# A change to a kernel

A Trainium2 kernel in raw Bass. Each change is traced through the code before it is run; then its result is given, and at the end why.

## The inputs

From the reference program:

~~~python
D_MODEL = 1024
BATCH = 1
SEQ = 1024
DEPTH = 1
DEC_BATCH = 8
DEC_SEQ = 1
PAST_LEN = 4096
PAGE_SIZE = 128
MEM_LEN = 256
CONV_CH = 512
CONV_WIDTH = 31
SWA_HEADS = 8
SWA_KV_HEADS = 2
SWA_GROUP = SWA_HEADS // SWA_KV_HEADS
SWA_HEAD_DIM = 64
WINDOW = 128
BLOCK = WINDOW
SWA_SCALE = SWA_HEAD_DIM ** -0.5
MEM_HEADS = 4
MEM_HEAD_DIM = 128
MEM_SCALE = MEM_HEAD_DIM ** -0.5
REL_BUCKETS = 32
REL_MAX_DIST = 128
PEER_HEADS = 8
PEER_N_KEYS = 128
PEER_N_EXPERTS = PEER_N_KEYS * PEER_N_KEYS
PEER_DK = 128
PEER_DK_HALF = PEER_DK // 2
PEER_TOPK = 16
PEER_BLOCK = 128
N_BRANCH = 3
EPS = 1e-6
NEG_INF = -1e30
W_GLU = 2 * CONV_CH
W_Q = SWA_HEADS * SWA_HEAD_DIM
W_KV = SWA_KV_HEADS * SWA_HEAD_DIM
W_QM = MEM_HEADS * MEM_HEAD_DIM
W_GATE = N_BRANCH * D_MODEL
IN_COLS = W_GLU + W_Q + 2 * W_KV + W_QM + W_GATE
IN_SPLITS = (W_GLU, W_GLU + W_Q, W_GLU + W_Q + W_KV, W_GLU + W_Q + 2 * W_KV, W_GLU + W_Q + 2 * W_KV + W_QM)
~~~

The reference program's inputs, by name, type and shape:

~~~text
x_prompt: float32 [1, 1024, 1024]
x_sample: float32 [8, 1, 1024]
cache_conv: float32 [1, 8, 30, 512]
cache_swa_k: float32 [1, 8, 128, 2, 64]
cache_swa_v: float32 [1, 8, 128, 2, 64]
cache_mem_k: float32 [1, 8, 256, 4, 128]
cache_mem_v: float32 [1, 8, 256, 4, 128]
mem_prompt: float32 [1, 256, 1024]
rel_bias_table: float32 [32, 8]
norm1_g: float32 [1, 1024]
w_in: float32 [1, 1024, 5376]
conv_dw_w: float32 [1, 31, 512]
conv_dw_b: float32 [1, 512]
conv_ln_g: float32 [1, 512]
conv_ln_b: float32 [1, 512]
w_conv_out: float32 [1, 512, 1024]
swa_sinks: float32 [1, 8]
w_swa_out: float32 [1, 512, 1024]
mem_norm_g: float32 [1, 1024]
w_mem_kv: float32 [1, 1024, 1024]
w_mem_out: float32 [1, 512, 1024]
w_out: float32 [1, 1024, 1024]
norm2_g: float32 [1, 1024]
peer_w_q: float32 [1, 1024, 1024]
peer_keys: float32 [1, 8, 2, 128, 64]
peer_w_down: float32 [1, 16384, 1024]
peer_w_up: float32 [1, 16384, 1024]
final_norm_g: float32 [1024]
~~~

## The kernel

This version passes the check below. Parts that the changes do not touch are left out, as marked.

~~~python
from contextlib import ExitStack
import concourse.bass as bass
from concourse import mybir
import math
import numpy as np
ALU = mybir.AluOpType
ACT = mybir.ActivationFunctionType
AX = mybir.AxisListType
F32 = mybir.dt.float32
U32 = mybir.dt.uint32
P = 128
D = 1024
SEQ = 1024
NB = 8
T = SEQ + NB
KD = D // P
NT = SEQ // P
# ... lines 18 to 26 left out
MSCALE = 128 ** -0.5
# ... lines 28 to 30 left out
HEADS = 8
TOPK = 16
SLOTS = HEADS * TOPK
NKEYS = 128
LOW = -3.0e38
CHUNKS = [("b", 0), ("a", 0), ("b", 1), ("a", 1), ("b", 2), ("a", 2), ("b", 3), ("a", 3), ("k", 0), ("v", 0)] + \
         [("q", c) for c in range(4)] + [("qm", c) for c in range(4)] + [("mem", c) for c in range(8)]
WRING = 6
# ... lines 39 to 44 stand in the diff
                 y_prompt, y_sample, conv_p, k_p, v_p, mk_p, mv_p, conv_s, k_s, v_s):
    scratch_line = nc.dram_tensor("scratch_line", (HEADS, LINE), F32, kind="Internal").ap()
    scratch_vs = nc.dram_tensor("scratch_vs", (NB, P), F32, kind="Internal").ap()
    scratch_x1 = nc.dram_tensor("scratch_x1", (T, D), F32, kind="Internal").ap()
    scratch_xb = nc.dram_tensor("scratch_xb", (NB, D), F32, kind="Internal").ap()
    scratch_sc = nc.dram_tensor("scratch_sc", (NB * HEADS, 2 * NKEYS), F32, kind="Internal").ap()
    scratch_ids = nc.dram_tensor("scratch_ids", (NB, SLOTS), U32, kind="Internal").ap()
    scratch_gate = nc.dram_tensor("scratch_gate", (NB, SLOTS), F32, kind="Internal").ap()
    with ExitStack() as ctx:
        arena = ctx.enter_context(nc.sbuf_tensor("arena", [P, 52100], F32))
        consts = ctx.enter_context(nc.sbuf_tensor("constants", [P, 1000], F32))
# ... lines 56 to 66 left out
        ident = consts[:, 0:128]
# ... lines 68 to 88 left out
        MG = 32768
# ... lines 90 to 95 left out
        def wait_loop(eng, sem, value):
            if isinstance(value, int) and value <= 0:
                return
            eng.wait_ge(sem, value)
            if not isinstance(value, int):
                eng.sem_inc(passed, 1)
        stores = sem("stores")
        n_stores = [0]
        def store(eng, dst, src):
            n_stores[0] += 16
            eng.dma_start(dst, src).then_inc(stores, 16)
# ... lines 107 to 126 left out
        with nc.Block() as block:
            @block.sync
            def _(sp):
# ... lines 130 to 145 left out
            def _(pool):
                pool.memset(ident, 0.0).then_inc(initialised, 1)
# ... lines 148 to 152 left out
                pool.affine_select(out=ident, in_=ident, compare_op=ALU.not_equal, fill=1.0, base=0,
# ... lines 154 to 158 left out
            def _(act):
# ... lines 160 to 167 left out
                act.activation(std.rearrange("p (g n) -> p g n", g=3), groups(0), ACT.Sqrt, bias=eps,
                               scale=1.0 / D).then_inc(std_ready, 1)
                act.activation(stdm, psum[:, 3, 0:MEM], ACT.Sqrt, bias=eps, scale=1.0 / D).then_inc(std_ready, 1)
                for i, (kind, c) in enumerate(CHUNKS):
                    if kind == "a":
                        continue
                    act.wait_ge(chunk_done, i + 1)
                    src = groups(i % 2)
                    if kind == "b":
# ... lines 177 to 182 left out
                        continue
                    if kind == "k":
                        act.activation(kN[:, 0, :], psum[:, 6, 0:P], ACT.Copy)
                        act.activation(kN[0:NB, 1, :], psum[0:NB, 6, P:2 * P], ACT.Copy)
                        dst = kT[:, P:P + T].rearrange("p (g n) -> p g n", g=3)
                    elif kind == "v":
                        for b in range(2):
                            act.activation(vN[:, 1 + 4 * b:5 + 4 * b, :],
                                           psum[:, 3 * (i % 2) + b, :].rearrange("p (t n) -> p t n", n=P), ACT.Copy)
# ... lines 192 to 196 left out
                    act.activation(dst, src, ACT.Copy).then_inc(set_free[i % 2], 1)
            @block.tensor
            def _(pe):
# ... lines 200 to 210 left out
                for i, (kind, c) in enumerate(CHUNKS):
# ... lines 212 to 216 left out
                    for k in range(KD):
                        if i == 0:
                            pe.wait_ge(h_ready, k + 1)
                        first, last = k == 0, k == KD - 1
                        if kind in ("a", "b", "k", "q", "qm"):
                            for g in range(3):
                                mm = pe.matmul(psum[:, s + g, 0:GC], w[:, k, :], hT[:, k, g * GC:(g + 1) * GC],
                                               start=first, stop=last)
# ... lines 225 to 249 left out
            def _(dve):
# ... lines 251 to 257 left out
                for k in range(KD):
                    dve.scalar_tensor_tensor(out=hT[:, k, :], in0=hT[:, k, :], scalar=g1s[:, k:k + 1], in1=std,
                                             op0=ALU.mult, op1=ALU.mult).then_inc(h_ready, 1)
                link(dve.reciprocal(stdm, stdm))
                for k in range(KD):
                    dve.scalar_tensor_tensor(out=mT[:, k, :], in0=mT[:, k, :], scalar=gms[:, k:k + 1], in1=stdm,
                                             op0=ALU.mult, op1=ALU.mult).then_inc(h_ready, 1)
# ... lines 265 to 273 left out
                for c in range(NC):
                    acc = yT[:, c, 0:SEQ]
# ... lines 276 to 297 left out
        with nc.Block() as block:
            @block.tensor
            def _(pe):
# ... lines 301 to 317 left out
            def _(dve):
                for g in range(3):
                    dve.wait_ge(lsum, g + 1)
                    for c in range(NC):
                        y = yT[:, c, g * GC:(g + 1) * GC]
                        dve.scalar_tensor_tensor(out=y, in0=psum[:, g, 0:GC], scalar=-1.0 / CH, in1=y,
                                                 op0=ALU.mult, op1=ALU.add).then_inc(lcent, 1)
                dve.wait_ge(lcent, 3 * NC)
                for g in range(3):
# ... lines 327 to 329 left out
                    for c in range(NC):
                        y = yT[:, c, g * GC:(g + 1) * GC]
                        dve.tensor_tensor(y, y, lnstd[:, g, :], ALU.mult).then_inc(lnorm, 1)
            @block.scalar
            def _(act):
# ... lines 335 to 354 left out
            def _(sp):
# ... lines 356 to 442 left out
        with nc.Block() as block:
            @block.sync
            def _(sp):
# ... lines 446 to 479 left out
            def _(pool):
# ... lines 481 to 500 left out
            def _(pe):
# ... lines 502 to 623 left out
            def _(dve):
# ... lines 625 to 631 left out
                for s in range(NU + 1):
# ... lines 633 to 638 left out
                    if s < NU:
# ... lines 640 to 645 left out
                        if kind == "swa":
# ... lines 647 to 652 left out
                            dve.tensor_scalar(nm[:, b], mx[:, b], -1.0, None, ALU.mult).then_inc(pre_done, 1)
                        else:
                            link(dve.tensor_reduce(mx[:, b], S, AX.X, ALU.max))
                            dve.tensor_scalar(nm[:, b], mx[:, b], -MSCALE, None, ALU.mult).then_inc(pre_done, 1)
# ... lines 657 to 674 left out
                dve.tensor_scalar(nms[0:32], mxs[0:32], -1.0, None, ALU.mult).then_inc(smax, 1)
                dve.wait_ge(kr_used, NB)
                link(dve.tensor_reduce(mxm[0:32], psum[0:32, 2, 0:MEM], AX.X, ALU.max))
                dve.tensor_scalar(nmm[0:32], mxm[0:32], -MSCALE, None, ALU.mult).then_inc(smax, 1)
# ... lines 679 to 684 left out
                dve.tensor_scalar(psm[0:32], psm[0:32], rdm[0:32], None, ALU.mult).then_inc(snorm, 1)
            @block.scalar
            def _(act):
# ... lines 688 to 697 left out
                act.activation(bias, turned_back, ACT.Copy).then_inc(bias_ready, 1)
                act.activation(bias0[:, :, P:2 * P], turned_back[:, :, P:2 * P], ACT.Copy).then_inc(bias_ready, 1)
                for s in range(NU + 2):
# ... lines 701 to 705 left out
                    if s < NU:
# ... lines 707 to 712 left out
                        for i in range(4):
                            src = prob[:, b, i, :] if kind == "swa" else S[:, i, :]
                            ins = act.activation(prob[:, b, i, :], src, ACT.Exp, bias=nm[:, b, i:i + 1],
                                                 scale=1.0 if kind == "swa" else MSCALE,
# ... lines 717 to 726 left out
                    if s >= 2:
# ... lines 728 to 736 left out
                        act.activation(dst, src, ACT.Copy).then_inc(o_done, 1)
# ... lines 738 to 747 left out
                act.activation(pst, psum[:, 4, 0:64].rearrange("p (j r) -> p j r", j=2), ACT.Copy).then_inc(scopy, 1)
# ... lines 749 to 778 left out
        with nc.Block() as block:
            @block.sync
            def _(sp):
# ... lines 782 to 787 left out
            def _(pe):
                for i, (m, br, g) in enumerate(pairs):
# ... lines 790 to 794 left out
                    first, n = groups3[g]
# ... lines 796 to 804 left out
            def _(act):
# ... lines 806 to 813 left out
            def _(dve):
# ... lines 815 to 836 left out
        xb = at(0, NT, D)
# ... lines 838 to 841 left out
        x1cur = at(21504, D)
        gfb = at(22528, D)
        ybuf = at(23552, D)
# ... lines 845 to 862 left out
        idD = at(E1 + 1920, SLOTS).bitcast(U32)
        idU = at(E1 + 2048, SLOTS).bitcast(U32)
# ... lines 865 to 867 left out
        coef = at(E1 + 2560, SLOTS)
        gel = at(E1 + 2688, SLOTS)
        diag = at(E1 + 2816, 4, P)
# ... lines 871 to 878 left out
        rowU = at(MG + DRING * D, URING, D)
# ... lines 880 to 894 left out
        xb_done = sem("xb_done")
# ... lines 896 to 898 left out
        xT_done = sem("xb_turned")
        xT_copied = sem("xb_turned_copied")
        pq_done = sem("peer_q_done")
        pq_copied = sem("peer_q_copied")
        sc_done = sem("peer_scores_done")
        sc_copied = sem("peer_scores_copied")
        smp_out = sem("sample_rows_out")
        sel = sem("select_step")
        sel_exp = sem("select_exp")
        xcur_here = sem("block_x_copied")
        ids_ready = sem("expert_lists_ready")
        gD = [sem(f"down_rows_here{i}") for i in range(DRING)]
        gU = [sem(f"up_rows_here{i}") for i in range(URING)]
        dot_done = sem("dots_done")
        gelu1 = sem("gelu_first_half")
        gelu2 = sem("gelu_second_half")
        coef1 = sem("coefficients_first_half")
        coef2 = sem("coefficients_second_half")
        gates_moved = sem("gates_moved")
        diag_ready = sem("diagonal_ready")
        up_done = sem("up_products_done")
        x1_here = sem("x1_here")
        y_sum = sem("y_summed")
        y_sq = sem("y_squared")
        y_std = sem("y_std")
        y_rec = sem("y_reciprocal")
        y_ready = sem("y_ready")
        y_out = sem("y_out")
# ... lines 927 to 929 left out
        def turn_x(pe, src, r):
            for k in range(KD):
                mm = pe.transpose(psum[:, 4 + k // 4, (k % 4) * P:(k % 4) * P + r], src[:, k * P:(k + 1) * P],
                                  ident[0:r, 0:r])
            mm.then_inc(xT_done, 1)
        def query_head(pe, h, r):
            for k in range(KD):
                mm = pe.matmul(psum[:, 6 + h // 4, (h % 4) * P:(h % 4) * P + r], wq[:, k, h * P:(h + 1) * P],
                               xbT[:, k, 0:r], start=(k == 0), stop=(k == KD - 1))
            if h == HEADS - 1:
                mm.then_inc(pq_done, 1)
        def score_keys(pe, r):
            for h in range(HEADS):
                mm = pe.matmul(psum[0:r, 4 + h // 2, (h % 2) * 256:(h % 2) * 256 + 256], pqT[:, h, 0:r],
                               keys[:, h, :], start=True, stop=True)
            mm.then_inc(sc_done, 1)
        def copy_xT(act, r):
            act.activation(xbT[:, :, 0:r], psum[:, 4:6, :].rearrange("p b (k n) -> p (b k) n", n=P)[:, :, 0:r],
                           ACT.Copy).then_inc(xT_copied, 1)
        def copy_q(act, r):
            act.activation(pqT[:, :, 0:r], psum[:, 6:8, :].rearrange("p b (k n) -> p (b k) n", n=P)[:, :, 0:r],
                           ACT.Copy).then_inc(pq_copied, 1)
        def copy_scores(act, dst, r):
            act.activation(dst[0:r].rearrange("p (b h) n -> p b (h n)", b=4), psum[0:r, 4:8, :], ACT.Copy)\
               .then_inc(sc_copied, 1)
        scur_heads = scur.rearrange("p h c n -> p h (c n)")
# ... lines 956 to 963 left out
        def select_head_ids(link, p, svh, sih, sfh, bh, cih, ijh, ijfh, pk, idh):
# ... lines 965 to 982 left out
            link(dve.tensor_tensor(o2, o1, sfh.unsqueeze(2).broadcast_to(full), ALU.mult))
            link(dve.tensor_reduce(pk, o2, AX.X, ALU.add))
            link(dve.scalar_tensor_tensor(out=idh, in0=pk[:, 0, :], scalar=float(NKEYS), in1=pk[:, 1, :],
                                          op0=ALU.mult, op1=ALU.add))
        def linker(dve, first):
            k = [0]
            def link(ins):
                k[0] += 1
                ins.then_inc(sel, 1)
                wait_loop(dve, sel, first + k[0])
# ... lines 993 to 1001 left out
        def gates_norm(link):
            link(nc.vector.tensor_reduce(hsum, gateN, AX.X, ALU.add))
            link(nc.vector.reciprocal(hrec, hsum))
            link(nc.vector.tensor_tensor(gateN, gateN, hrec.unsqueeze(2).broadcast_to(gate_full), ALU.mult))
        HALF = SLOTS // 2
        with nc.Block() as block:
            @block.sync
            def _(sp):
                for i, (k0, k1) in enumerate(WO_SLICES):
                    sp.dma_start(wo[:, k0:k1, :], w_o[:, k0:k1, :]).then_inc(wo_here[i], 16)
                sp.dma_start(g2b, bass.AP(tensor=g2.tensor, offset=g2.offset, ap=[[0, P], [1, D]])).then_inc(g2_here, 16)
                for n in range(NT + 1):
                    if n >= 2 and n < NT:
                        sp.wait_ge(x1_out[n % 2], 16 * (n // 2))
                        sp.wait_ge(xb_done, n - 1)
# ... lines 1017 to 1025 left out
                    if 1 <= n:
                        sp.wait_ge(x1_done, n)
                        sp.dma_start(scratch_x1[(n - 1) * P:n * P, :], xin[:, (n - 1) % 2, :])\
                          .then_inc(x1_out[(n - 1) % 2], 16)
                sp.wait_ge(x1_done, NT + 1)
                sp.dma_start(scratch_x1[SEQ:T, :], x1s[0:NB, :]).then_inc(x1_out[0], 16)
                sp.wait_ge(xb_done, NT + 1)
# ... lines 1033 to 1037 left out
            def _(pool):
                pool.memset(keys, 0.0).then_inc(key_zero, 1)
                pool.wait_ge(sel, 24 * HEADS // 2)
                pool.tensor_copy(idD[:, :HALF], idN[:, :HALF]).then_inc(ids_ready, 1)
                pool.wait_ge(ids_ready, 1)
                for j in range(HALF):
                    if j < DRING:
                        pool.wait_ge(o_mm, j + 1)
                    else:
                        pool.wait_ge(dot_done, j - DRING + 1)
                    pool.indirect_dma_start(rowD[:, j % DRING, :], None, w_down,
                                            bass.IndirectOffsetOnAxis(ap=idD[:, j:j + 1], axis=0))\
                        .then_inc(gD[j % DRING], 16)
                pool.wait_ge(sel, 24 * HEADS)
                pool.tensor_copy(idD[:, HALF:], idN[:, HALF:]).then_inc(ids_ready, 1)
            @block.tensor
            def _(pe):
                for n in range(NT + 1):
# ... lines 1056 to 1058 left out
                    for k in range(KD):
                        if n == 0:
                            for i, (k0, _) in enumerate(WO_SLICES):
# ... lines 1062 to 1068 left out
                    if n == 1:
                        pe.wait_ge(xb_done, 1)
                        turn_x(pe, xb[:, 0, :], P)
                        pe.wait_ge(wq_here, 48)
                        pe.wait_ge(xT_copied, 1)
                        for h in range(HEADS):
# ... lines 1075 to 1080 stand in the diff
                def residual_and_norm(n):
                    r = tile_rows(n)
                    x1 = xin[:, n % 2, :] if n < NT else x1s[0:NB, :]
                    dst = xb[:, n, :] if n < NT else xbs[0:NB, :]
# ... lines 1085 to 1091 left out
                    dve.scalar_tensor_tensor(out=dst, in0=x1, scalar=st2[0:r, n:n + 1], in1=g2b[0:r, :],
                                             op0=ALU.mult, op1=ALU.mult).then_inc(xb_done, 1)
                def dots_of_block_0(first, last):
                    for j in range(first, last):
                        dve.wait_ge(gD[j % DRING], (j // DRING + 1) * 16)
                        dve.tensor_tensor_reduce(rowD[:, j % DRING, :], rowD[:, j % DRING, :], xcur, 1.0, 0.0,
                                                 ALU.mult, ALU.add, dots[:, j:j + 1]).then_inc(dot_done, 1)
# ... lines 1099 to 1101 left out
                dve.wait_ge(sc_copied, 1)
# ... lines 1103 to 1116 left out
                dots_of_block_0(done[-1], HALF)
# ... lines 1118 to 1121 left out
            def _(act):
                act.wait_ge(initialised, 5)
                for n in range(NT + 1):
                    r = tile_rows(n)
                    x1 = xin[:, n % 2, :] if n < NT else x1s[0:NB, :]
                    dst = xb[:, n, :] if n < NT else xbs[0:NB, :]
# ... lines 1128 to 1131 left out
                    act.activation(s_, s_, ACT.Sqrt, bias=eps[0:r], scale=1.0 / D).then_inc(x1_std, 1)
                    if n == 1:
                        act.wait_ge(xb_done, 1)
                        act.activation(xcur, xb[:, 0, :], ACT.Copy).then_inc(xcur_here, 1)
                        act.wait_ge(xT_done, 1)
                        copy_xT(act, P)
                        act.wait_ge(pq_done, 1)
# ... lines 1139 to 1144 stand in the diff
        ssc = at(G0, 2, NKEYS)
        ids_s = at(G0 + 256, TOPK).bitcast(U32)
        gate_s = at(G0 + 272, TOPK)
# ... lines 1148 to 1152 left out
        acc = at(G0 + 4096, D)
# ... lines 1154 to 1162 left out
        SAMPLE_DOWN = (NT * SLOTS // DRING + 1) * 16
# ... lines 1164 to 1167 left out
        smask = sem("sample_mask")
        up_dve = sem("up_products_of_dve")
        sup = sem("sample_up")
# ... lines 1171 to 1195 stand in the diff
                    body(it)
                with eng.Fori(3, NT - 1) as it:
                    body(it)
                body(NT - 1)
                body(NT)
# ... lines 1201 to 1235 stand in the diff
                            pool.indirect_dma_start(rowD[:, j % DRING, :], None, w_down,
                                                    bass.IndirectOffsetOnAxis(ap=idD[:, j:j + 1], axis=0))\
                                .then_inc(gD[j % DRING], 16)
                        if last and j == 8:
                            pool.wait_ge(lists_in, 32)
                            for b in range(NB):
                                pool.indirect_dma_start(rowD[:, b, :], None, w_down,
                                                        bass.IndirectOffsetOnAxis(ap=idcols[:, b:b + 1], axis=0))\
                                    .then_inc(gD[b], 16)
                        if last and j == 36:
                            for b in range(NB):
                                pool.wait_ge(sdot, b + 1)
                                pool.indirect_dma_start(rowD[:, b, :], None, w_up,
                                                        bass.IndirectOffsetOnAxis(ap=idcols[:, b:b + 1], axis=0))\
                                    .then_inc(gD[b], 16)
                pool.memset(cmask, 0.0).then_inc(smask, 1)
                pool.wait_ge(ids_ready, 2)
# ... lines 1253 to 1269 stand in the diff
                    wait_loop(dve, gelu2, it)
                    dve.tensor_tensor(coef[:, HALF:], gel[:, HALF:], gateD[:, HALF:], ALU.mult).then_inc(coef2, 1)
                    wait_loop(dve, coef2, it)
                    if kind(it)[0]:
                        dve.tensor_copy(gateD, gateN.rearrange("p h k -> p (h k)")).then_inc(gates_moved, 1)
                def step(it):
                    down, up, select, _, write = kind(it)
                    link = linker(dve, (it + 1) * SEL_OPS) if select else None
                    samples_chosen = isinstance(it, int) and it + 1 == NT
                    at_keys, at_ids, at_gates, at_gates_norm = AT_KEYS, AT_IDS, AT_GATES, AT_GATES_NORM
# ... lines 1280 to 1291 stand in the diff
                            norm_out(it)
                        if select and j in at_keys:
                            if at_keys[j] == 0:
                                wait_loop(dve, sc_copied, it + 2)
                            block_keys(link, at_keys[j])
                        if select and j in at_ids:
                            if at_ids[j] == 0 and up:
                                wait_loop(dve, ids_ready, it * 4)
                            if at_ids[j] == HEADS // 2:
                                wait_loop(dve, ids_ready, it * 4 + 2)
                            block_ids(link, at_ids[j])
                        if j == AT_COEF1:
                            wait_loop(dve, gelu1, it + 1)
                            wait_loop(dve, gates_moved, it + 1)
                            dve.tensor_tensor(coef[:, :HALF], gel[:, :HALF], gateD[:, :HALF], ALU.mult)\
                               .then_inc(coef1, 1)
                        if select and j == at_gates:
                            gates_shift(link)
                        if select and j == at_gates_norm:
# ... lines 1311 to 1319 left out
                        if samples_chosen and j == 96:
# ... lines 1321 to 1323 left out
                            link2(dve.tensor_scalar(gg, gg, hrec[0:R2, 0:1], None, ALU.mult))
                        if begun(it, j):
                            continue
                        if j == 0:
                            wait_loop(dve, xcur_here, it + 1)
                        wait_loop(dve, gD[j % DRING], (it * (SLOTS // DRING) + j // DRING + 1) * 16)
                        dve.tensor_tensor_reduce(rowD[:, j % DRING, :], rowD[:, j % DRING, :], xcur, 1.0, 0.0,
                                                 ALU.mult, ALU.add, dots[:, j:j + 1]).then_inc(dot_done, 1)
# ... lines 1332 to 1334 left out
                    ins.then_inc(sel2, 1)
                    dve.wait_ge(sel2, k[0])
                gg = gate_s[0:R2]
# ... lines 1338 to 1355 stand in the diff
                    if 4 <= q < 8:
                        for b in (2 * q - 8, 2 * q - 7):
                            dve.wait_ge(gD[b], SAMPLE_DOWN)
                            dve.tensor_tensor_reduce(rowD[:, b, :], rowD[:, b, :], xbc[:, b, :], 1.0, 0.0, ALU.mult,
                                                     ALU.add, dcols[:, b:b + 1]).then_inc(sdot, 1)
                    if q == 12:
                        dve.wait_ge(sgel, 1)
                        dve.wait_ge(lists_in, 32)
                        dve.tensor_tensor(ccols, gcols, gatecols, ALU.mult).then_inc(scoef, 1)
                        dve.wait_ge(scoef, 1)
# ... lines 1366 to 1395 stand in the diff
                    if score is None:
                        score = it_scores[0]
                    last = isinstance(it, int) and it == NT
# ... lines 1399 to 1412 stand in the diff
                        if j == 4 and up:
# ... lines 1414 to 1420 stand in the diff
                            copy_xT(act, r)
# ... lines 1422 to 1437 stand in the diff
                            act.wait_ge(sel2, 25)
                            act.activation(gate_s[0:R2], gate_s[0:R2], ACT.Exp).then_inc(sx, 1)
# ... lines 1440 to 1460 stand in the diff
                        act.activation(xcur, xb[:, bass.ds(it + 1, 1), :].rearrange("p a d -> p (a d)"),
                                       ACT.Copy).then_inc(xcur_here, 1)
                it_scores = [True]
                for it in range(3):
                    step(it)
                with act.Fori(3, NT - 2) as it:
                    step(it)
# ... lines 1468 to 1474 stand in the diff
                    down, up, _, score, _ = kind(it)
                    if score is None:
                        score = True
# ... lines 1478 to 1491 stand in the diff
                            wait_loop(pe, sc_copied, it + 2)
                            turn_x(pe, xbs[0:NB, :] if samples else xnext, r)
                        if score and 18 <= j < 50 and j % 4 == 2:
                            if j == 18:
                                wait_loop(pe, xT_copied, it + 3)
                            query_head(pe, (j - 18) // 4, r)
# ... lines 1498 to 1504 stand in the diff
                                for h in range(2):
                                    mm = pe.matmul(psum[0:NB, 2 + h, :], cmask[:, b, :],
# ... lines 1507 to 1526 stand in the diff
                with pe.Fori(3, NT - 2) as it:
                    step(it)
                for it in range(NT - 2, NT + 1):
# ... lines 1530 to 1558 stand in the diff
                sp.dma_start(scratch_gate.rearrange("b (h k) -> (b h) k", h=HEADS), gate_s[0:R2])\
                  .then_inc(lists_out, 16)
                sp.wait_ge(lists_out, 32)
                with nc.allow_non_contiguous_dma("a list of 1024 words, turned"):
                    sp.dma_start(idcols, scratch_ids.rearrange("b s -> s b")).then_inc(lists_in, 16)
                    sp.dma_start(gatecols, scratch_gate.rearrange("b s -> s b")).then_inc(lists_in, 16)
                sp.wait_ge(dot_done, NT * SLOTS)
# ... lines 1566 to 1576 stand in the diff
            def _(sp):
                sp.wait_ge(stores, n_stores[0])
# ... lines 1579 to 1596 left out
def lay_out(x_prompt, x_sample, cache_conv, cache_swa_k, cache_swa_v, cache_mem_k, cache_mem_v, mem_prompt,
# ... lines 1598 to 1609 left out
    for kind, c in CHUNKS:
# ... lines 1611 to 1619 left out
    for m in range(KD):
        for br in range(3):
            g = slices(w[:, gate0 + br * D + m * P:gate0 + br * D + (m + 1) * P])
            gates.append(np.concatenate([g, slices(outs[br][:, m * P:(m + 1) * P])], axis=1))
    order = [2 * hf + cc + 4 * j for hf in range(2) for j in range(2) for cc in range(2)]
    sinks = swa_sinks[0]
    return {
# ... lines 1627 to 1633 left out
        "sinks_s": np.repeat(sinks.reshape(2, 4).T, NB, axis=0),
# ... lines 1635 to 1646 left out
def kernel(**inputs):
# ... lines 1648 to 1656 left out
    for i, (shape, _) in enumerate(_OUTS):
# ... lines 1658 to 1660 left out
    return tuple(r.results[0][f"out_{i}"].reshape(full) for i, (_, full) in enumerate(_OUTS))
~~~

## The check

Each version is built for the chip and then run in the instruction-level simulator with its race detector on. The run must end, and the outputs must be finite and agree with the reference within bounds. A version can fail by a data race, a semaphore race, a deadlock, NaN or inf, wrong values, a read of memory that it has not written, or a refusal by the build. The simulator fills memory that was never written with NaN and refuses most reads of bytes that still belong to an earlier tile.

## Change 1, to the kernel above

~~~diff
--- before.py
+++ after.py
@@ -39,6 +39,8 @@
 DRING = 8
 URING = 4
 SEL_OPS = HEADS * 24 + 4
+KEYS_READ = 24 * (HEADS - 1) + 10
+LAG = 80
 def build_kernel(nc, x_prompt, x_sample, xT, memT, w_chunks, w_gates, w_o, w_q, keysT, bias_tab, onehot, sinks_bc,
                  sinks_s, g1, gm, g2, gf, conv_w, conv_b, ln_g, ln_b, cacheT, cache_conv, cache_k, cache_v,
                  cache_kT, memkT, cache_mv, w_down, w_up,
@@ -1075,6 +1077,14 @@
                             query_head(pe, h, P)
                         pe.wait_ge(pq_copied, 1)
                         score_keys(pe, P)
+                pe.wait_ge(xb_done, 2)
+                pe.wait_ge(sc_copied, 1)
+                turn_x(pe, xb[:, 1, :], P)
+                pe.wait_ge(xT_copied, 2)
+                for h in range(HEADS):
+                    query_head(pe, h, P)
+                pe.wait_ge(pq_copied, 2)
+                score_keys(pe, P)
             @block.vector
             def _(dve):
                 link = linker(dve, 0)
@@ -1139,6 +1149,13 @@
                         copy_q(act, P)
                         act.wait_ge(sc_done, 1)
                         copy_scores(act, scur_heads, P)
+                act.wait_ge(xT_done, 2)
+                copy_xT(act, P)
+                act.wait_ge(pq_done, 2)
+                copy_q(act, P)
+                act.wait_ge(sc_done, 2)
+                act.wait_ge(sel, KEYS_READ)
+                copy_scores(act, scur_heads, P)
                 act.wait_ge(sel, SEL_OPS - 3)
                 act.activation(gateN, gateN, ACT.Exp).then_inc(sel_exp, 1)
         G0 = MG + (DRING + URING) * D
@@ -1171,25 +1188,29 @@
         sy = sem("sample_y")
         sysq = sem("sample_y_squared")
         systd = sem("sample_y_std")
-        AT_SUM, AT_COEF2, AT_OUT = 1, 8, 12
+        AT_COEF2, AT_COEF1 = 8, 72
+        AT_SUM, AT_SQUARES, AT_OUT = LAG + 1, LAG + 6, LAG + 12
         AT_KEYS = {16 + 10 * h: h for h in range(HEADS)}
         AT_IDS = {21 + 10 * h: h for h in range(HEADS)}
-        AT_COEF1, AT_GATES, AT_GATES_NORM = 74, 98, 112
-        AT_LISTS2, AT_LISTS1 = 24, 96
-        FIRST_LAST = (NT - 1) * SLOTS
+        AT_GATES, AT_GATES_NORM = 98, 112
+        AT_UP2, AT_DOWN2, AT_UP1, AT_DOWN1 = 14, 24, LAG - 2, 96
+        UPS = NT * SLOTS - LAG
+        def has_up(it, j):
+            if not isinstance(it, int):
+                return True
+            return j < LAG if it == NT else it >= 1 or j >= LAG
         def on_dve(it, j):
             return isinstance(it, int) and it == NT and j % URING == URING - 1
-        def begun(it, j):
-            return isinstance(it, int) and it == 0 and j < HALF
         def wait_row_used(eng, it, j):
             if isinstance(it, int) and it == NT and j >= URING:
                 if on_dve(it, j):
                     eng.wait_ge(up_dve, j // URING)
                 else:
-                    eng.wait_ge(up_done, FIRST_LAST + (j // URING - 1) * (URING - 1) + j % URING + 1)
+                    eng.wait_ge(up_done, UPS + (j // URING - 1) * (URING - 1) + j % URING + 1)
             else:
-                wait_loop(eng, up_done, (it - 1) * SLOTS + j - URING + 1)
-        KEYS_READ = 24 * (HEADS - 1) + 10
+                wait_loop(eng, up_done, (it - 1) * SLOTS + (j + SLOTS - LAG - URING + 1))
+        def begun(it, j):
+            return isinstance(it, int) and it == 0 and j < HALF
         with nc.Block() as block:
             def steps(body, eng):
                 for it in range(3):
@@ -1201,35 +1222,37 @@
             def kind(it):
                 if not isinstance(it, int):
                     return True, True, True, None, True
-                return it < NT, it >= 1, it + 1 < NT, it + 2 <= NT, it >= 2
+                return it < NT, it >= 1, it + 1 < NT, it + 2 <= NT, 1 <= it < NT
             @block.gpsimd
             def _(pool):
                 def step(it):
-                    down, up, _, _, _ = kind(it)
+                    down, before, select, _, _ = kind(it)
                     last = isinstance(it, int) and it == NT
-                    for j in range(SLOTS):
-                        if j == AT_LISTS2 and up:
+                    for j in range(LAG if last else SLOTS):
+                        if j == AT_UP2 and before:
                             wait_loop(pool, up_done, (it - 1) * SLOTS)
+                            pool.tensor_copy(idU[:, HALF:], idD[:, HALF:]).then_inc(ids_ready, 1)
+                            wait_loop(pool, ids_ready, it * 4 + (0 if last else 1))
+                        if j == AT_DOWN2 and before and down:
                             wait_loop(pool, dot_done, it * SLOTS)
-                            pool.tensor_copy(idU[:, HALF:], idD[:, HALF:]).then_inc(ids_ready, 1)
-                            wait_loop(pool, ids_ready, it * 4 + 1)
-                            wait_loop(pool, sel, (it + 1) * SEL_OPS if not last else NT * SEL_OPS)
+                            wait_loop(pool, sel, (it + 1) * SEL_OPS)
                             pool.tensor_copy(idD[:, HALF:], idN[:, HALF:]).then_inc(ids_ready, 1)
                             wait_loop(pool, ids_ready, it * 4 + 2)
-                        if j == AT_LISTS1 and down:
-                            wait_loop(pool, dot_done, it * SLOTS + HALF)
-                            if up:
+                        if j == AT_UP1 and down:
+                            if before:
                                 wait_loop(pool, up_done, (it - 1) * SLOTS + HALF)
                             pool.tensor_copy(idU[:, :HALF], idD[:, :HALF]).then_inc(ids_ready, 1)
                             wait_loop(pool, ids_ready, it * 4 + 3)
-                            if kind(it)[2]:
-                                wait_loop(pool, sel, (it + 1) * SEL_OPS + 24 * HEADS // 2)
+                        if j == AT_DOWN1 and select:
+                            wait_loop(pool, dot_done, it * SLOTS + HALF)
+                            wait_loop(pool, sel, (it + 1) * SEL_OPS + 24 * HEADS // 2)
                             pool.tensor_copy(idD[:, :HALF], idN[:, :HALF]).then_inc(ids_ready, 1)
                             wait_loop(pool, ids_ready, it * 4 + 4)
-                        if up:
+                        if has_up(it, j):
                             wait_row_used(pool, it, j)
+                            u = (j - LAG) % SLOTS
                             pool.indirect_dma_start(rowU[:, j % URING, :], None, w_up,
-                                                    bass.IndirectOffsetOnAxis(ap=idU[:, j:j + 1], axis=0))\
+                                                    bass.IndirectOffsetOnAxis(ap=idU[:, u:u + 1], axis=0))\
                                 .then_inc(gU[j % URING], 16)
                         if down and not begun(it, j):
                             wait_loop(pool, dot_done, it * SLOTS + j - DRING + 1)
@@ -1253,17 +1276,17 @@
                 steps(step, pool)
             @block.vector
             def _(dve):
-                def sum_up(it):
-                    wait_loop(dve, up_done, (it - 1) * SLOTS if not isinstance(it, int) or it <= NT else NT * SLOTS - SLOTS // URING)
-                    wait_loop(dve, x1_here, (it - 1) * 16)
-                    wait_loop(dve, y_out, (it - 2) * 16)
+                def sum_up(n, products):
+                    wait_loop(dve, up_done, products)
+                    wait_loop(dve, x1_here, n * 16)
+                    wait_loop(dve, y_out, (n - 1) * 16)
                     dve.tensor_tensor(ybuf.rearrange("p (h n) -> p h n", h=2),
                                       x1cur.rearrange("p (h n) -> p h n", h=2), psum[:, 0:2, :], ALU.add)\
                        .then_inc(y_sum, 1)
-                def norm_out(it):
-                    wait_loop(dve, y_std, it - 1)
+                def norm_out(n):
+                    wait_loop(dve, y_std, n)
                     dve.reciprocal(mrec, msq).then_inc(y_rec, 1)
-                    wait_loop(dve, y_rec, it - 1)
+                    wait_loop(dve, y_rec, n)
                     dve.scalar_tensor_tensor(out=ybuf, in0=ybuf, scalar=mrec, in1=gfb, op0=ALU.mult,
                                              op1=ALU.mult).then_inc(y_ready, 1)
                 def second_half(it):
@@ -1280,12 +1303,12 @@
                     if isinstance(it, int) and it == 0:
                         at_keys = {HALF + 7 * h: h for h in range(HEADS)}
                         at_ids = {HALF + 7 * h + 3: h for h in range(HEADS)}
-                        at_gates, at_gates_norm = SLOTS - 8, SLOTS - 2
+                        at_gates, at_gates_norm = 118, 126
                     if not down:
                         return
                     for j in range(SLOTS):
                         if j == AT_SUM and write:
-                            sum_up(it)
+                            sum_up(it, it * SLOTS)
                         if j == AT_COEF2 and up:
                             second_half(it)
                         if j == AT_OUT and write:
@@ -1338,18 +1361,16 @@
                 dve.wait_ge(gf_here, 16)
                 dve.wait_ge(gates_moved, 1)
                 steps(step, dve)
-                sum_up(NT)
                 second_half(NT)
-                norm_out(NT)
-                for j in range(URING - 1, SLOTS, URING):
+                for j in range(URING - 1, LAG, URING):
                     q = j // URING
-                    dve.wait_ge(gU[URING - 1], ((NT - 1) * (SLOTS // URING) + q + 1) * 16)
-                    row = rowU[:, URING - 1, :]
+                    dve.wait_ge(gU[URING - 1], (UPS // URING + q + 1) * 16)
+                    row, u = rowU[:, URING - 1, :], j + SLOTS - LAG
                     if q == 0:
-                        dve.tensor_scalar(acc, row, coef[:, j:j + 1], None, ALU.mult).then_inc(up_dve, 1)
+                        dve.tensor_scalar(acc, row, coef[:, u:u + 1], None, ALU.mult).then_inc(up_dve, 1)
                     else:
                         dve.wait_ge(up_dve, q)
-                        dve.scalar_tensor_tensor(out=acc, in0=row, scalar=coef[:, j:j + 1], in1=acc, op0=ALU.mult,
+                        dve.scalar_tensor_tensor(out=acc, in0=row, scalar=coef[:, u:u + 1], in1=acc, op0=ALU.mult,
                                                  op1=ALU.add).then_inc(up_dve, 1)
                     if q == 4:
                         dve.wait_ge(xbc_here, 16 * NB)
@@ -1366,30 +1387,30 @@
                         dve.wait_ge(smask, 1)
                         for b in range(NB):
                             dve.tensor_copy(cmask[:, b, b:b + 1], ccols[:, b:b + 1]).then_inc(smask, 1)
-                    if q == 22:
+                    if q == 18:
                         dve.wait_ge(sup, NB)
                         dve.tensor_tensor(ys[0:NB].rearrange("p (h n) -> p h n", h=2),
                                           x1keep[0:NB].rearrange("p (h n) -> p h n", h=2), psum[0:NB, 2:4, :],
                                           ALU.add).then_inc(sy, 1)
-                    if q == 26:
+                    if q == 19:
                         dve.wait_ge(systd, 1)
                         dve.reciprocal(mrec[0:NB, ], msq[0:NB]).then_inc(sy, 1)
                         dve.wait_ge(sy, 2)
                         dve.scalar_tensor_tensor(out=ys[0:NB], in0=ys[0:NB], scalar=mrec[0:NB], in1=gfb[0:NB],
                                                  op0=ALU.mult, op1=ALU.mult).then_inc(sy, 1)
                 dve.wait_ge(sy, 3)
-                dve.wait_ge(up_dve, SLOTS // URING)
+                dve.wait_ge(up_dve, LAG // URING)
                 dve.wait_ge(x1_here, NT * 16)
                 dve.tensor_tensor(x1cur, x1cur, acc, ALU.add).then_inc(up_dve, 1)
-                dve.wait_ge(up_dve, SLOTS // URING + 1)
-                sum_up(NT + 1)
-                norm_out(NT + 1)
+                dve.wait_ge(up_dve, LAG // URING + 1)
+                sum_up(NT, NT * SLOTS - LAG // URING)
+                norm_out(NT)
             @block.scalar
             def _(act):
-                def squares(it):
-                    wait_loop(act, y_sum, it - 1)
+                def squares(n):
+                    wait_loop(act, y_sum, n)
                     act.activation(x1cur, ybuf, ACT.Square, accum_out=msq).then_inc(y_sq, 1)
-                    wait_loop(act, y_sq, it - 1)
+                    wait_loop(act, y_sq, n)
                     act.activation(msq, msq, ACT.Sqrt, bias=eps, scale=1.0 / D).then_inc(y_std, 1)
                 def step(it):
                     down, up, select, score, write = kind(it)
@@ -1399,14 +1420,8 @@
                     samples = isinstance(it, int) and it + 2 == NT
                     samples_chosen = isinstance(it, int) and it + 1 == NT
                     r = NB if samples else P
-                    if isinstance(it, int) and it == 0:
-                        act.wait_ge(xT_done, 2)
-                        copy_xT(act, P)
-                        act.wait_ge(pq_done, 2)
-                        copy_q(act, P)
-                        act.wait_ge(sc_done, 2)
-                        copy_scores(act, scur_heads, P)
-                    for j in range(SLOTS):
+                    first = isinstance(it, int) and it == 0
+                    for j in range(LAG if last else SLOTS):
                         if j == 2 and score and not samples:
                             act.activation(xnext, xb[:, bass.ds(it + 2, 1), :].rearrange("p a d -> p (a d)"),
                                            ACT.Copy).then_inc(xnext_ready, 1)
@@ -1414,7 +1429,7 @@
                             wait_loop(act, dot_done, it * SLOTS)
                             wait_loop(act, coef2, it - 1)
                             act.activation(gel[:, HALF:], dots[:, HALF:], ACT.Gelu).then_inc(gelu2, 1)
-                        if j == 6 and write:
+                        if j == AT_SQUARES and write:
                             squares(it)
                         if j == 14 and score:
                             wait_loop(act, xT_done, it + 3)
@@ -1422,16 +1437,16 @@
                         if j == 56 and score:
                             wait_loop(act, pq_done, it + 3)
                             copy_q(act, r)
-                        if j == 70 and down:
+                        if j == AT_COEF1 - 4 and down:
                             wait_loop(act, dot_done, it * SLOTS + HALF)
                             if up:
                                 wait_loop(act, coef1, it)
                             act.activation(gel[:, :HALF], dots[:, :HALF], ACT.Gelu).then_inc(gelu1, 1)
-                        if j == 94 and score:
+                        if j == (116 if first else 94) and score:
                             wait_loop(act, sc_done, it + 3)
                             wait_loop(act, sel, (it + 1) * SEL_OPS + KEYS_READ)
                             copy_scores(act, scs if samples else scur_heads, r)
-                        if j == 106 and select:
+                        if j == (124 if first else 106) and select:
                             wait_loop(act, sel, (it + 2) * SEL_OPS - 3)
                             act.activation(gateN, gateN, ACT.Exp).then_inc(sel_exp, 1)
                         if samples_chosen and j == 86:
@@ -1440,21 +1455,22 @@
                         if last and j == 40:
                             act.wait_ge(sdot, NB)
                             act.activation(gcols, dcols, ACT.Gelu).then_inc(sgel, 1)
-                        if last and j == 98:
+                        if last and j == LAG - 3:
                             act.wait_ge(sy, 1)
                             act.activation(ysq[0:NB], ys[0:NB], ACT.Square, accum_out=msq[0:NB]).then_inc(sysq, 1)
                             act.wait_ge(sysq, 1)
                             act.activation(msq[0:NB], msq[0:NB], ACT.Sqrt, bias=eps[0:NB], scale=1.0 / D)\
                                .then_inc(systd, 1)
-                        if up:
-                            if j == 0:
-                                wait_loop(act, coef1, it)
-                            if j == HALF:
+                        if has_up(it, j):
+                            u = (j - LAG) % SLOTS
+                            if u == 0:
+                                wait_loop(act, coef1, it + 1)
+                            if u == HALF:
                                 wait_loop(act, coef2, it)
                             if on_dve(it, j):
                                 continue
                             wait_row_used(act, it, j)
-                            act.activation(diag[:, j % 4, :], ident, ACT.Copy, scale=coef[:, j:j + 1])\
+                            act.activation(diag[:, j % 4, :], ident, ACT.Copy, scale=coef[:, u:u + 1])\
                                .then_inc(diag_ready, 1)
                     if select:
                         wait_loop(act, dot_done, (it + 1) * SLOTS)
@@ -1468,7 +1484,7 @@
                 for it in range(NT - 2, NT + 1):
                     step(it)
                 act.wait_ge(sy, 2)
-                squares(NT + 1)
+                squares(NT)
             @block.tensor
             def _(pe):
                 def step(it):
@@ -1478,14 +1494,7 @@
                     last = isinstance(it, int) and it == NT
                     samples = isinstance(it, int) and it + 2 == NT
                     r = NB if samples else P
-                    if isinstance(it, int) and it == 0:
-                        turn_x(pe, xb[:, 1, :], P)
-                        pe.wait_ge(xT_copied, 2)
-                        for h in range(HEADS):
-                            query_head(pe, h, P)
-                        pe.wait_ge(pq_copied, 2)
-                        score_keys(pe, P)
-                    for j in range(SLOTS):
+                    for j in range(LAG if last else SLOTS):
                         if score and j == 8:
                             if not samples:
                                 wait_loop(pe, xnext_ready, it + 1)
@@ -1498,7 +1507,7 @@
                         if score and j == 62:
                             wait_loop(pe, pq_copied, it + 3)
                             score_keys(pe, r)
-                        if last and j == 64:
+                        if last and j == 60:
                             pe.wait_ge(smask, NB + 1)
                             for b in range(NB):
                                 pe.wait_ge(gD[b], SAMPLE_UP)
@@ -1507,20 +1516,19 @@
                                                    rowD[:, b, h * 512:(h + 1) * 512], start=(b == 0),
                                                    stop=(b == NB - 1))
                                 mm.then_inc(sup, 1)
-                        if up:
-                            if j == 0:
-                                wait_loop(pe, y_sum, it - 1)
-                            if on_dve(it, j):
-                                continue
-                            wait_loop(pe, gU[j % URING], ((it - 1) * (SLOTS // URING) + j // URING + 1) * 16)
+                        if has_up(it, j) and not on_dve(it, j):
+                            u = (j - LAG) % SLOTS
+                            if u == 0:
+                                wait_loop(pe, y_sum, it)
+                            wait_loop(pe, gU[j % URING], (it * (SLOTS // URING) + (j - LAG) // URING + 1) * 16)
                             if last:
-                                pe.wait_ge(diag_ready, FIRST_LAST + j // URING * (URING - 1) + j % URING + 1)
+                                pe.wait_ge(diag_ready, UPS + j // URING * (URING - 1) + j % URING + 1)
                             else:
-                                wait_loop(pe, diag_ready, (it - 1) * SLOTS + j + 1)
+                                wait_loop(pe, diag_ready, it * SLOTS + (j - LAG) + 1)
                             for h in range(2):
                                 mm = pe.matmul(psum[:, h, :], diag[:, j % 4, :],
                                                rowU[:, j % URING, h * 512:(h + 1) * 512],
-                                               start=(j == 0), stop=(j == (SLOTS - 2 if last else SLOTS - 1)))
+                                               start=(u == 0), stop=(u == (SLOTS - 2 if last else SLOTS - 1)))
                             mm.then_inc(up_done, 1)
                 for it in range(3):
                     step(it)
@@ -1530,29 +1538,28 @@
                     step(it)
             @block.sync
             def _(sp):
-                def fetch_x1(it):
-                    wait_loop(sp, y_std, it - 2)
-                    sp.dma_start(x1cur, scratch_x1[bass.ds((it - 2) * P, P), :]).then_inc(x1_here, 16)
-                def write_block(it):
-                    wait_loop(sp, y_ready, it - 1)
-                    sp.dma_start(y_prompt[bass.ds((it - 2) * P, P), :], ybuf).then_inc(y_out, 16)
-                def step(it):
-                    if not kind(it)[4]:
-                        return
-                    fetch_x1(it)
-                    write_block(it)
+                def fetch_x1(n):
+                    wait_loop(sp, y_std, n - 1)
+                    sp.dma_start(x1cur, scratch_x1[bass.ds((n - 1) * P, P), :]).then_inc(x1_here, 16)
+                def write_block(n):
+                    wait_loop(sp, y_ready, n)
+                    sp.dma_start(y_prompt[bass.ds((n - 1) * P, P), :], ybuf).then_inc(y_out, 16)
+                def step(n):
+                    fetch_x1(n)
+                    write_block(n)
                 sp.dma_start(gfb, bass.AP(tensor=gf.tensor, offset=gf.offset, ap=[[0, P], [1, D]])).then_inc(gf_here, 16)
                 sp.dma_start(x1keep[0:NB], scratch_x1[SEQ:T, :]).then_inc(ss_here, 16)
-                for it in range(3):
-                    step(it)
-                with sp.Fori(3, NT - 1) as it:
-                    step(it)
+                for n in (1, 2):
+                    step(n)
+                with sp.Fori(3, NT - 1) as n:
+                    step(n)
+                fetch_x1(NT - 1)
                 sp.wait_ge(sc_copied, NT + 1)
                 sp.dma_start(scratch_sc.rearrange("(b h) n -> b (h n)", h=HEADS),
                              scs[0:NB].rearrange("p h n -> p (h n)")).then_inc(smp_out, 16)
                 sp.wait_ge(smp_out, 32)
                 sp.dma_start(ssc[0:R2], scratch_sc.rearrange("r (c n) -> r c n", c=2)).then_inc(ss_here, 16)
-                step(NT - 1)
+                write_block(NT - 1)
                 fetch_x1(NT)
                 sp.wait_ge(sel2, 24 + 4)
                 sp.dma_start(scratch_ids.rearrange("b (h k) -> (b h) k", h=HEADS), ids_s[0:R2]).then_inc(lists_out, 16)
@@ -1566,11 +1573,9 @@
                 for b in range(NB):
                     sp.dma_start(xbc[:, b, :], bass.AP(tensor=scratch_xb.tensor, offset=b * D, ap=[[0, P], [1, D]]))\
                       .then_inc(xbc_here, 16)
-                write_block(NT)
-                fetch_x1(NT + 1)
                 sp.wait_ge(sy, 3)
                 store(sp, y_sample, ys[0:NB, :])
-                write_block(NT + 1)
+                write_block(NT)
                 sp.wait_ge(y_out, 16 * NT)
         with nc.Block() as block:
             @block.sync
~~~

### Trace

1. The diff, in order.
- `KEYS_READ` (24*7+10 = 178) and `LAG = 80` become module names.
- First block, PE and ACT: block 1's transpose, queries and scores move in (PSUM banks 4-7, `xbT`, `pqT`, `scur`).
- Constants, `has_up`, `wait_row_used` and `kind` change. Up product `u = (j-LAG)%128` now starts in its own block's iteration.
- Pool: `idU`/`idD` copies at j = 14, 24, 78, 96, and new `rowU` indices.
- DVE: `sum_up`/`norm_out` take n; the tail has 20 products; sample sums are at q = 18, 19.
- ACT: squares at 86, sample squares at 77, first-trip points 116 and 124, new `coef` index.
- PE: new waits, start and stop on banks 0-1.
- SP: `fetch_x1` and `write_block` are renumbered and reordered.

2. First block. Does the second `turn_x` overwrite banks in use? PE waits `sc_copied` 1, so ACT has read banks 4-7. `xT_copied` 2 and `pq_copied` 2 separate the next stages. ACT writes `xbT` after `xT_done` 2, behind the first queries in PE order; the Trainium skill's TensorE page states that MATMULs start and complete in program order. `xb[:,1]` is covered by `xb_done` 2. `scur` still feeds block 0's selection, but ACT waits `sel` 178, the end of head 7's keys at 24 operations a head. DVE reaches that with `sc_copied` 1 only. Then `SEL_OPS-3` follows, so no cycle appears. Closed.

3. Up numbering. At (it, j) the global product is it*128+j-80.
- it=0: j=80..127 give products 0..47.
- it=1, j=0 is 48; j=79 is 127.
- it=7 ends with 943. it=8 has j=0..79, of which PE does 60 and DVE 20. `UPS` = 944.

The slot `j%4` equals product%4, since 80 and 128 divide by 4. `wait_row_used` needs product-3: at (1,0) the code gives 0+45 = 48-3. At (0,84) it gives 1. At (8,3) it gives 896+48 = 944. At (8,4) it gives 944+0+0+1 = 945, PE's j=0. At (8,7) `up_dve` 1 is j=3. These cover `rowU` and `diag` alike.

4. PE waits. `gU` is (it*32+(j-80)//4+1)*16; at (1,0) it is 13*16, and product 48 is the thirteenth use of slot 0. The DVE tail starts at (236+0+1)*16, product 947. `diag_ready` at (8,4) is 944+3+0+1 = 948, after three PE diagonals of j=0..2. Start falls at u=0. Stop falls at 127, or 126 at the last (j=78, a PE product). All agree.

5. Lists. `ids_ready` is 2 on entry. it=0 gives 3 and 4; it=1 gives 5, 6, 7, 8. it=7 gives 29, 30, 31, with no `AT_DOWN1` because select is false. it=8 gives 32, which is `it*4+0`. At j=14 `idD`'s second half still holds block it-1, and u=64 is first used at j=16. At j=78 the first half of `idU` is replaced; products 78 and 79 use u=126, 127. `up_done` (it-1)*128+64 proves the old first half used. `idD` is overwritten at 24 and 96 only after the copies' `ids_ready` and the dots. DVE's waits `it*4` and `it*4+2` match those counts.

6. Coefficients. ACT at j=80 waits `coef1` it+1, made by DVE at 72 from ACT's `gelu1` at 68. The old first half was read by diagonals up to j=15; by 68 ACT has waited for products past them. `coef2` it is waited at u=64, j=16; DVE makes it at j=8 from ACT's j=4. `gateD` moves at j=8, so at j=72 it holds block it and `gates_moved` is it+1. The tail's first DVE read, `coef[:,51]`, follows the gU row, whose issue followed product 943, whose diagonal followed `coef1` 8.

7. Do banks 0-1 close a cycle? PE at j=80 waits `y_sum` it. DVE at j=81 waits `up_done` it*128, which is j=79. Pool's up 80 needs only j=76, so down 80 is issued and DVE arrives. Squares at ACT 86 follow, and `norm_out` at DVE 92 needs them. For it=1..7 there are seven sums, and the eighth uses 1024-20 = 1004 = 944+60 products.

8. First trip. ACT at 116 waits for head 7's keys, on DVE at 64+49 = 113. ACT at 124 waits for the shift at 118, behind ids at 116. DVE at 126 needs that exponential. ACT's diagonals up to 115 and 123 are already out, so pool can feed DVE's 113 and 118.

9. SP. Fetch(7) waits `y_std` 6, available at it=6, j=86; `sc_copied` 9 comes at j=94. The sample scores do not depend on `y_ready` 7. Write(7), then fetch(8) on `y_std` 7, then `sel2` 28 at it=7 follow in DVE's order. At ACT j=86 of it=7 `squares` precedes the `sel2` 25 wait, so DVE's j=92 is not held by it. The exact DVE points of the sample selection are left out.

10. A removed ordering: pool at (8,8) overwrites `rowD[0..7]`, last read by dots 120..127 of it=7. Previously PE's j=0 waited for `y_sum` from DVE after its loop, and that chain is gone. Sync's `dot_done` 1024 wait comes after `lists_in`, so it does not help. But pool first issues up 8, waiting `up_done` 945+3 = 948, which is PE's j=4. Its diagonal is behind ACT's j=4 block, `wait_loop(act, dot_done, it * SLOTS)` = 1024. All dots are therefore done.

11. Tail.
- Pool at 36 needs `sdot` from DVE q=4..7 (j≤31).
- ACT at 40 makes `sgel`; DVE q=12 (j=51) uses it.
- PE at 60 makes `sup`; DVE q=18 (j=75) makes `sy` 1.
- ACT at 77 waits for it. Diagonals up to 76 are out, so pool's ups 76-79 need only products 72-74 and `up_dve` 19, incremented before the `sup` wait. Row 79 arrives and q=19 gets `systd`.

`msq` is reused only after `sy` 2, and `mrec` after `sy` 3. `y_out` ends at 8*16.

12. Every count met agrees, including first and last trips. The riskiest access is pool's sample write to `rowD` at (8,8), closed by ACT's `dot_done` 1024 wait ahead of diagonal 4. The remaining doubt is overlays in left-out layout lines. The forecast is that the version passes.

Verdict before the run: it passes the check (chance of passing: 86 in 100).

### Result

The version passed the check.

## Why change 1 passed

A near version deadlocked:

~~~text
DeadlockException: Deadlock detected!
simulate(): machine quiescent with 17 timeline(s) still parked — deadlock:
  core 0 I-11547: parked on SemWait { wait: SyncWait { sync_type: semaphore, id: 210, ant_name: Some("expert_lists_ready"), wait_mode: sem_ge_imm, wait_value: Some(33), wait_reg: None }, receive_overhead_ns: 8 }
  core 0 I-15537: parked on SemWait { wait: SyncWait { sync_type: semaphore, id: 222, ant_name: Some("up_rows_here3"), wait_mode: sem_ge_imm, wait_value: Some(3840), wait_reg: None }, receive_overhead_ns: 11 }
[cut]
~~~

From that version to this one:

~~~diff
--- before.py
+++ after.py
@@ -1233,5 +1233,5 @@
                             wait_loop(pool, up_done, (it - 1) * SLOTS)
                             pool.tensor_copy(idU[:, HALF:], idD[:, HALF:]).then_inc(ids_ready, 1)
-                            wait_loop(pool, ids_ready, it * 4 + 1)
+                            wait_loop(pool, ids_ready, it * 4 + (0 if last else 1))
                         if j == AT_DOWN2 and before and down:
                             wait_loop(pool, dot_done, it * SLOTS)
~~~

The change could most easily have broken in the last trip's count of `ids_ready`. The first block leaves it at 2. Trip 0 adds 2, reaching 4, and each of trips 1 to 6 adds 4, reaching 28. Trip 7 adds only three: the copy at `AT_DOWN1` now stands under `select`, which is false at 7, where the old copy stood under `down`. So it ends at 31. Trip 8 makes one copy, at j = 14, reaching 32, and `AT_DOWN2` is skipped because `down` is false.

The wait `it * 4 + (0 if last else 1)` asks for 32 in trip 8 and is met. The near version's `it * 4 + 1` asks for 33, which nothing can supply. Its message shows this: `expert_lists_ready` parked at 33 (likely Pool, at j = 14). The other printed wait, `up_rows_here3` at 3840, is 16 * 240. That fits the DVE tail at q = 3, (236 + 3 + 1) * 16, which needs row j = 15, and Pool issues that row only after the parked wait.

The rule comes from the code: a `wait_ge` needs increments that add up to its value, and a skipped copy takes one away. The passing run settles nothing about the chip.

The trace in hindsight. The forecast was right, and step 5 decided it: "it=8 gives 32, which is `it*4+0`", with trip 7 ending at 31 because `select` is false.

Step 5 has one false phrase: "products 78 and 79 use u=126, 127". By step 3's numbering product 78 has u = 78; it is positions j = 78 and 79 that have u = 126 and 127. Step 11 has the same slip: "products 72-74" are positions j = 72 to 74, products 1016 to 1018 in step 3's numbering. Neither changes a wait.

Step 2's ten key operations per head and step 9's sample selection rested partly on left-out lines. The pass settles, for the simulator, those and the overlay doubt of step 12.

To carry over. When a change moves or re-guards a semaphore's increments in a software-pipelined loop, recount the total through the last two trips, where guards such as `select` and `down` turn false, and compare it with each wait value computed from the trip number.
